# A change to a kernel

A Trainium2 kernel in raw Bass. Each change is traced through the code before it is run; then its result is given, and at the end why.

## The inputs

From the reference program:

~~~python
D_MODEL = 1024
BATCH = 1
SEQ = 1024
DEPTH = 1
DEC_BATCH = 8
DEC_SEQ = 1
PAST_LEN = 1024
PAGE_SIZE = 128
MIX_WIDTH = D_MODEL
HEAD_DIM = 64
CONV_A_WIDTH = MIX_WIDTH // 4
CONV_A_KERNEL = 31
H_DELTA = (3 * MIX_WIDTH) // (8 * HEAD_DIM)
H_FOX = (3 * MIX_WIDTH) // (8 * HEAD_DIM)
DELTA_WIDTH = H_DELTA * HEAD_DIM
FOX_WIDTH = H_FOX * HEAD_DIM
SHORT_CONV = 4
DELTA_CHUNK = 64
Q_BLOCK = 128
FORGET_BIAS_INIT = 2.0
D_FF = ((-(-8 * D_MODEL // 3) + 255) // 256) * 256
SPLITS = [
    CONV_A_WIDTH,
    2 * CONV_A_WIDTH,
    2 * CONV_A_WIDTH + 3 * DELTA_WIDTH,
    2 * CONV_A_WIDTH + 4 * DELTA_WIDTH,
    2 * CONV_A_WIDTH + 4 * DELTA_WIDTH + H_DELTA,
    2 * CONV_A_WIDTH + 4 * DELTA_WIDTH + 2 * H_DELTA,
    2 * CONV_A_WIDTH + 4 * DELTA_WIDTH + 2 * H_DELTA + 3 * FOX_WIDTH,
]
N_IN = SPLITS[-1] + H_FOX
kernel_name = 'hymba_conformer_gdn_fox_step'
~~~

The reference program's inputs, by name, type and shape:

~~~text
x_prompt: float32 [1, 1024, 1024]
x_sample: float32 [8, 1, 1024]
cache_k: float32 [1, 80, 128, 6, 64]
cache_v: float32 [1, 80, 128, 6, 64]
cache_logf: float32 [1, 80, 128, 6]
page_table: int32 [8, 8]
state_conv_a: float32 [1, 8, 30, 256]
state_conv_b: float32 [1, 8, 3, 1152]
state_delta: float32 [1, 8, 6, 64, 64]
w_in: float32 [1, 1024, 3218]
conv_a_w: float32 [1, 31, 256]
conv_a_b: float32 [1, 256]
ln_a_g: float32 [1, 256]
ln_a_b: float32 [1, 256]
conv_b_w: float32 [1, 4, 1152]
a_log: float32 [1, 6]
dt_bias: float32 [1, 6]
norm_b_g: float32 [1, 64]
f_bias: float32 [1, 6]
w_out: float32 [1, 1024, 1024]
g_pre_mix: float32 [1, 1024]
g_post_mix: float32 [1, 1024]
g_pre_ffn: float32 [1, 1024]
g_post_ffn: float32 [1, 1024]
w_gate: float32 [1, 1024, 2816]
w_up: float32 [1, 1024, 2816]
w_down: float32 [1, 2816, 1024]
~~~

## The kernel

This version passes the check below. Parts that the changes do not touch are left out, as marked.

~~~python
from contextlib import ExitStack
import concourse.bass as bass
import numpy as np
from concourse import mybir
F32 = mybir.dt.float32
F32R = mybir.dt.float32r
I32 = mybir.dt.int32
ALU = mybir.AluOpType
ACT = mybir.ActivationFunctionType
AX_X = mybir.AxisListType.X
P = 128
D = 1024
SEQ = 1024
NS = 8
T = SEQ + NS
KD = D // P
NG = 3
TG = T // NG
NT = 12
TT = T // NT
HD = 64
H = 6
PAIRS = H // 2
DW = H * HD
CA = 256
KA = 31
# ... lines 27 to 29 left out
NC = SEQ // P
PAGE = 128
NPAGE = 8
# ... lines 33 to 41 left out
T_A, T_GATE, T_QB, T_KB, T_VB, T_Z, T_QC, T_KC = 0, 2, 4, 7, 10, 13, 16, 19
# ... lines 43 to 46 left out
G_PRE_MIX, G_POST_MIX, G_PRE_FFN, G_POST_FFN, CONV_A_B, LN_G, LN_B, CONV_A_W = 0, 8, 16, 24, 32, 34, 36, 38
# ... lines 48 to 51 left out
O_CONST = BASE
O_VTOK = O_CONST + 16640
O_PROJ = O_VTOK + 9 * NV * 4 + 24
O_H = O_PROJ + NPROJ * T * 4
O_W = O_H + 2 * KD * T * 4
O_END = 229344
COLS = KD * T * 4
O_FOX = O_END - 3 * NS * NPAGE * H * 4 - 1024
# ... lines 60 to 72 left out
def semaphores(nc, ctx, *names):
    got = [nc.alloc_semaphore(n) for n in names]
    ctx.own.extend(got)
    return got
# ... lines 77 to 86 left out
    m.ident = put("ident", [P, P])
# ... lines 88 to 115 left out
    at = nc.alloc_sbuf_tensor_at
# ... lines 117 to 133 left out
    at = nc.alloc_sbuf_tensor_at
# ... lines 135 to 147 left out
    at = nc.alloc_sbuf_tensor_at
# ... lines 149 to 172 left out
        src = m.rows_dram[e, :, c].unsqueeze(0).broadcast_to([HD, 2, 2 * PAIRS * HD])
# ... lines 174 to 177 left out
class RowNorm:
    def __init__(self, nc, ctx, tag, off):
        at = nc.alloc_sbuf_tensor_at
        self.sums, self.mean, self.root, self.work = [
            at(f"{tag}_{t}", [P, NC + 1], F32, offset=off + n * 64) for n, t in enumerate(("sums", "mean", "root", "work"))]
        self.squared, self.with_eps, self.rooted, self.inverted, self.chain = semaphores(
            nc, ctx, *[f"{tag}_{n}" for n in ("squared", "with_eps", "rooted", "inverted", "chain")])
        self.steps = 0
    def square(self, act, src, junk, c, n):
        act.activation(junk, src, ACT.Square, accum_out=self.sums[0:n, c:c + 1]).then_inc(self.squared, 1)
    def take_root(self, act, batch, c, n, count=1):
        act.wait_ge(self.with_eps, batch + 1)
        act.activation(self.root[0:n, c:c + count], self.mean[0:n, c:c + count], ACT.Sqrt).then_inc(self.rooted, 1)
    def take_mean(self, dve, c, n, count=1, seen=None):
        dve.wait_ge(self.squared, c + count if seen is None else seen)
        dve.tensor_scalar(self.mean[0:n, c:c + count], self.sums[0:n, c:c + count], 1.0 / D, RMS_EPS, ALU.mult,
                          ALU.add).then_inc(self.with_eps, 1)
    def invert(self, dve, batch, c, n, count=1):
        r, w, mean = [t[0:n, c:c + count] for t in (self.root, self.work, self.mean)]
        def step(instruction):
            instruction.then_inc(self.chain, 1)
            self.steps += 1
            dve.wait_ge(self.chain, self.steps)
        dve.wait_ge(self.rooted, batch + 1)
        step(dve.reciprocal(r, r))
        if count == 1:
            step(dve.tensor_scalar(w, r, r, mean, ALU.mult, ALU.mult))
            step(dve.tensor_scalar(w, w, -0.5, 1.5, ALU.mult, ALU.add))
            dve.tensor_scalar(r, r, w, None, ALU.mult).then_inc(self.inverted, 1)
            return
        step(dve.tensor_tensor(w, r, r, ALU.mult))
        step(dve.tensor_tensor(w, w, mean, ALU.mult))
        step(dve.tensor_scalar(w, w, -0.5, 1.5, ALU.mult, ALU.add))
        dve.tensor_tensor(r, r, w, ALU.mult).then_inc(self.inverted, 1)
    def factor(self, c, n):
        return self.root[0:n, c:c + 1]
# ... lines 214 to 223 left out
def inverse_root(dve, step, small, rooted):
    dve.wait_ge(rooted, 1)
    step(dve.reciprocal(small[:, 1], small[:, 1]))
    step(dve.tensor_tensor(small[:, 2], small[:, 1], small[:, 1], ALU.mult))
    step(dve.tensor_tensor(small[:, 2], small[:, 2], small[:, 0], ALU.mult))
    step(dve.tensor_scalar(small[:, 2], small[:, 2], -0.5, 1.5, ALU.mult, ALU.add))
    return dve.tensor_tensor(small[:, 1], small[:, 1], small[:, 2], ALU.mult)
class WeightRing:
    def __init__(self, nc, ctx, tag, off):
        at = nc.alloc_sbuf_tensor_at
# ... lines 234 to 239 left out
        at = nc.alloc_sbuf_tensor_at
        tiles = NC + 1
        rows_of = lambda c: P if c < NC else NS
# ... lines 243 to 264 left out
        x_in = semaphores(nc, ctx, *[f"x_in{n}" for n in range(4)])
# ... lines 266 to 320 left out
                def square(c):
                    n = rows_of(c)
                    act.wait_ge(x_in[c % 4], 16 * (c // 4 + 1))
                    if c >= 3:
                        act.wait_ge(turned, c - 2)
                    norm.square(act, x[c % 4][0:n], xs[c % 3][0:n], c, n)
                    norm.take_root(act, c, c, n)
# ... lines 328 to 442 left out
def project_and_convolve(nc, m, h_hi, h_lo, begun):
    with Phase(nc) as ctx:
        at = nc.alloc_sbuf_tensor_at
# ... lines 446 to 467 left out
        of_tile = lambda t: O_PROJ + t * T * 4
        in_z = Place(of_tile(T_Z), of_tile(T_QC))
# ... lines 470 to 476 left out
        sa_rows = in_k("sa_rows", [4 * (KA - 1), 2, CA])
        tap_a = in_k("tap_a", [P, NS, KA - 1])
# ... lines 479 to 489 stand in the diff
        in_a.at = of_tile(T_A) + 4608
        own_scored = in_a("own_scored", [NS, DW])
        neg_c = in_a("neg_c", [P, H, NC])
        cum_rows = in_a("cum_rows", [H * NC, 3, P])
        root_a = at("pc_root_a", [NG * 32, TG], F32, offset=O_FOX + NS * NPAGE * H * 4)
        root_a_hl = at("pc_root_a_hl", [NG * 32, TG], F32R, offset=O_FOX + NS * NPAGE * H * 4)
        work_a = at("pc_work_a", [NG * 32, TG], F32, offset=in_a.at - 3 * P * 4)
# ... lines 497 to 514 left out
        u = pad[:, :, KA - 1:]
        sq_a = pad[:, :, 0:T]
# ... lines 517 to 528 stand in the diff
        k_stored = semaphores(nc, ctx, *[f"pc_k_stored{b0}" for b0 in range(2)])
        args, exps, ones, logs, gates_done, later_summed, own_done, k_own_stored, gates_stored, head_cut = semaphores(
            nc, ctx, *["gt_" + n for n in ("args", "exps", "ones", "logs", "done", "later_summed", "own_done", "k_own_stored", "stored", "head_cut")])
        cum_exps, beta_exp_done = semaphores(nc, ctx, "gt_cum_exps", "gt_beta_exp")
        (first_kept, first_argued, first_decayed, first_scaled, first_q_exp, first_qd, first_lower, first_qk, first_chosen,
         first_t_done) = semaphores(nc, ctx, *["d0_" + n for n in (
# ... lines 535 to 537 left out
        group = lambda g: slice(g * TG, (g + 1) * TG)
# ... lines 539 to 569 left out
        number = {what: n for n, what in enumerate(side_work)}
# ... lines 571 to 579 left out
        with nc.Block() as block:
            @block.sync
            def _(sp):
                for n in range(2):
                    sp.dma_start(sa_rows[:, n], m.state_conv_a[0, n * 4:(n + 1) * 4].rearrange(
                        "b w c -> (b w) c")).then_inc(states_in, 16)
                sp.dma_start(sb_rows[:], m.state_conv_b[0].rearrange("b w c -> (b w) c")).then_inc(states_in, 16)
                sp.dma_start(m.o_conv_a_s[0, :, 0:KA - 2], m.state_conv_a[0, :, 1:KA - 1]).then_inc(stored, 16)
                sp.dma_start(m.o_conv_b_s[0, :, 0:KB - 2], m.state_conv_b[0, :, 1:KB - 1]).then_inc(stored, 16)
                sp.dma_start(m.o_v_p[0, 0].rearrange("(c p) h d -> p c (h d)", p=P), m.vtok[:, 0:NC, 0:DW]).then_inc(
                    stored, 16)
# ... lines 591 to 596 stand in the diff
# ... lines 597 to 614 left out
            def _(pool):
# ... lines 616 to 630 left out
# ... lines 631 to 636 stand in the diff
                pool.wait_ge(filled, number["k_rows", 1, 0] + 1)
                wait_emptied(pool, number["cums",])
# ... lines 639 to 648 left out
                turned = m.d_tt0[:, 1]
# ... lines 650 to 655 left out
            def _(pe):
                def fill(n):
# ... lines 658 to 691 left out
                    elif kind == "b_rows":
                        g, = what
                        pe.wait_ge(b_raw, 3 * g + 3)
                        for j in range(3):
# ... lines 696 to 705 stand in the diff
                        for c in range(4):
                            last = pe.transpose(bank[:, c * P:(c + 1) * P],
                                                m.proj[:, T_KC + j, (4 * b0 + c) * P:(4 * b0 + c + 1) * P], m.ident[:])
                    elif kind == "mean":
                        g, = what
                        pe.wait_ge(a_conv, 2 * KA)
# ... lines 712 to 721 left out
                    elif kind == "a_spread":
                        g, = what
                        rows = slice(g * 32, (g + 1) * 32)
# ... lines 725 to 792 left out
            def _(act):
# ... lines 794 to 798 left out
                def take(s):
                    act.wait_ge(multiplied, s + 1)
                    t = order[s]
                    to, bank = grouped(u[:, t] if t < T_GATE else m.proj[:, t]), main[s % 2][:, :, 0:TG]
# ... lines 803 to 822 left out
                def out_rows(j, b0):
# ... lines 824 to 827 left out
# ... lines 828 to 835 stand in the diff
                        :, 4 * b0:4 * b0 + 4, j * P:(j + 1) * P], k_rows[b0][:]).then_inc(k_stored[b0], 16)
                def conv_rows(g):
                    bank = empty("b_rows", g)
                    act.copy(b_rows[:, g * DW:(g + 1) * DW], bank[0:KB - 1 + NS, 0:DW]).then_inc(emptied_act, 1)
# ... lines 840 to 852 left out
                for s in range(1, N):
# ... lines 854 to 870 left out
                    if s == 5:
                        act.wait_ge(gates_done, 1)
                        act.copy(a_rows[:], empty("a_rows")[0:KA - 1 + NS, 0:CA]).then_inc(emptied_act, 1)
                    if s - 1 in CONV:
                        silu(s - 1 - CONV[0])
                    if s == 8:
# ... lines 877 to 883 stand in the diff
                        act.wait_ge(sel_in, 16)
                        act.copy(sel_hl[:], sel_rows[:]).then_inc(sel_cut, 1)
                    if s == 13:
                        wait_emptied(act, number["b_rows", 2])
# ... lines 888 to 929 left out
            def _(dve):
# ... lines 931 to 978 left out
                def empty(*what):
                    n = number[what]
                    dve.wait_ge(filled, n + 1)
                    return side[n % 2]
                def sums(j):
                    bank = empty("sums", j)[0:NG * 32, 0:TG]
# ... lines 985 to 1000 stand in the diff
                    dve.scalar_tensor_tensor(out=part_of, in0=part_of, scalar=SCALE if j < 3 else 1.0,
                                             in1=empty("spread", j, g)[:, 0:TG], op0=ALU.mult, op1=ALU.mult).then_inc(
                                                 emptied_dve, 1)
# ... lines 1004 to 1032 left out
                for s in range(1, N):
# ... lines 1034 to 1081 left out
                    elif s == 4:
# ... lines 1083 to 1093 stand in the diff
                    elif s == 13:
# ... lines 1095 to 1120 left out
                    if s == 19:
# ... lines 1122 to 1124 left out
                        dve.wait_ge(a_rooted, 1)
                        step(dve.reciprocal(root_a[:], root_a[:]))
                        dve.tensor_scalar(work_a[:], sums_a, 1.0 / CA, LN_EPS, ALU.mult, ALU.add).then_inc(emptied_dve, 1)
                        wait_emptied(dve, number["a_sums",])
                        step(dve.tensor_tensor(work_a[:], work_a[:], root_a[:], ALU.mult))
# ... lines 1130 to 1136 stand in the diff
                        step(dve.tensor_tensor(own_scored[:], own_k_rows[:], m.fs_q_rows[:], ALU.mult))
# ... lines 1138 to 1156 left out
        at = nc.alloc_sbuf_tensor_at
# ... lines 1158 to 1184 left out
        rows = [m.first_rows, m.d_second_rows]
# ... lines 1186 to 1619 left out
        at = nc.alloc_sbuf_tensor_at
# ... lines 1621 to 1641 left out
        rows = put("rows", [P, DW])
# ... lines 1643 to 1659 left out
        small = put("small", [P, 3, (NC + 1) * H])
# ... lines 1661 to 1684 left out
        wide = lambda g: slice(g * 512, (g + 1) * 512)
# ... lines 1686 to 2247 left out
def mix_and_feed(nc, m):
    with Phase(nc) as ctx:
        at = nc.alloc_sbuf_tensor_at
        tiles = NC + 1
        chunk_at = (NC,) + tuple(range(NC))
        rows_of = lambda c: P if c < NC else NS
        tokens = lambda c: slice(c * P, c * P + rows_of(c))
        rows_at = lambda p: rows_of(chunk_at[p])
        tokens_at = lambda p: tokens(chunk_at[p])
        group = lambda g: slice(g * TG, (g + 1) * TG)
# ... lines 2258 to 2260 left out
        KH = KD // 2
        BLOCK = KH * TH * 4
        STAT = KH * P * 4
        near, next_to, mid, far = O_PROJ, O_PROJ + COLS, O_PROJ + 2 * COLS, O_H + COLS
        x = [at(f"mo_x{s}", [P, D], F32, offset=O_VTOK + s * 4096) for s in range(2)]
        mix_g = at("mo_mix_g", [P, D], F32, offset=O_VTOK + 8192)
        post = RowNorm(nc, ctx, "mo_post", O_VTOK + 12288)
        pre = RowNorm(nc, ctx, "mo_pre", O_VTOK + 12288 + 256)
# ... lines 2269 to 2271 left out
        buf = [at(f"mo_buf{s}", [P, D], F32, offset=mid + 8192 + s * 4096) for s in range(2)]
        h2 = at("h2", [P, KD, T], F32, offset=O_H)
        h2_lo = at("h2_lo", [P, KD, T], F32R, offset=O_H)
        o_hi, o_raw, o_lo, o_in, o_hi_cut, o_lo_cut = m.o_hi, m.o_raw, m.o_lo, m.o_in, m.o_hi_cut, m.o_lo_cut
        low, high = slice(0, KH), slice(KH, KD)
# ... lines 2277 to 2287 left out
        w_hi = [at(f"ff_w_hi{s}", [P, KH, P], F32R, offset=near + 2 * s * STAT) for s in range(4)]
        w_lo = [at(f"ff_w_lo{s}", [P, KH, P], F32R, offset=near + (2 * s + 1) * STAT) for s in range(4)]
        off = near + 8 * STAT + 8192
# ... lines 2291 to 2296 stand in the diff
        sums = [at(f"ff_sum{n}", [P, KH, P], F32, offset=mid + n * STAT) for n in range(4)]
# ... lines 2298 to 2332 left out
        ff_g = at("ff_g", [P, D], F32, offset=O_VTOK + 4096)
        ps = m.ps
        bank = lambda b: ps[:, b]
# ... lines 2336 to 2342 stand in the diff
        tasks = [(0, 1), (1, 1), (0, 2), (1, 2), (0, 6), (0, 7), (0, 5), (1, 7), (0, 4), (0, 3), (1, 6), (1, 5), (1, 4),
# ... lines 2344 to 2386 left out
        (mix_g_in, ff_g_in, y_hi_cut, y_lo_cut, mixed, scaled, x1_done, h_done, turned, h2_done,
         own_hi_cut, own_lo_cut, t13_done, tail_done, t2_done, t4_done, moving_hi, moving_lo, b22_lo_cut) = semaphores(
            nc, ctx, *["mo_" + n for n in (
                "mix_g_in", "ff_g_in", "y_hi_cut", "y_lo_cut", "mixed", "scaled", "x1_done",
                "h_done", "turned", "h2_done", "own_hi_cut", "own_lo_cut", "t13_done", "tail_done", "t2_done", "t4_done",
# ... lines 2392 to 2397 stand in the diff
         summed_dve, stored, t_summed, t_stored, s3_done, s2_done, s1_sum_done, s4_done, last_hi_cut, last_lo_cut, copied,
         u3_summed, c22_summed) = semaphores(
# ... lines 2400 to 2411 left out
        g2 = m.cols_a[:, G_PRE_FFN:G_PRE_FFN + KD]
# ... lines 2413 to 2430 left out
        with nc.Block() as block:
# ... lines 2432 to 2440 stand in the diff
                    for f in range(2):
# ... lines 2442 to 2472 left out
                    sp.dma_start(m_raw[s][:], m.ops_dram[OPERAND[j // pairs], k]).then_inc(step_in[s], 16)
# ... lines 2474 to 2493 stand in the diff
                    store_hidden(i - 1)
# ... lines 2495 to 2534 left out
            def _(pool):
# ... lines 2536 to 2559 left out
                def operand_sums(i):
# ... lines 2561 to 2568 left out
                    pool.wait_ge(t_summed, 4 * i + 1)
# ... lines 2570 to 2581 stand in the diff
                weight_sums(0, 1)
# ... lines 2583 to 2600 left out
            @block.scalar
# ... lines 2602 to 2615 stand in the diff
                    act.wait_ge(w_in[u % 2], 32 * (u // 2 + 1))
# ... lines 2617 to 2663 left out
                def square(t):
                    n = rows_of(end_order[t])
                    act.wait_ge(end_turned, t + 1)
                    if t >= 2:
                        act.wait_ge(end.squared, t - 1)
                    if t == LAST_TWO[1]:
                        act.wait_ge(end_scaled, t)
                    end.square(act, ps[0:n, end_banks(t)], halves(junk[t % 2][0:n]), end_order[t], n)
                def take_root(batch):
                    c0, count, _ = batches[batch]
                    end.take_root(act, batch, c0, P, count)
                cut_y(1)
                for k in m.o_first[1:]:
                    act.wait_ge(o_in[k], 16)
                    act.copy(o_hi[:, k], o_raw[k][:]).then_inc(o_hi_cut, 1)
# ... lines 2679 to 2709 stand in the diff
# ... lines 2710 to 2765 left out
            def _(dve):
                def cut_y(p):
# ... lines 2768 to 2770 left out
                    dve.tensor_tensor(y_lo[:, blocks, tokens_at(p)], m.yT[:, blocks, tokens_at(p)],
# ... lines 2772 to 2778 stand in the diff
                    c = chunk_at[p]
                    cols = slice(c * P, min((c + 1) * P, TH))
# ... lines 2781 to 2920 left out
                dve.memset(end.sums[:], 1.0).then_inc(sums_set, 1)
                dve.memset(end_eps[:], RMS_EPS).then_inc(sums_set, 1)
                cut_y(1)
                for n, k in enumerate(m.o_first[1:], 1):
# ... lines 2925 to 2959 stand in the diff
                dve.tensor_tensor(t2[:, :, tail], h2[:, high, other(tail)], h2[:, low, tail], ALU.subtract).then_inc(
# ... lines 2961 to 3034 left out
            def _(pe):
                def mix(p):
# ... lines 3037 to 3051 stand in the diff
                                part = slice(s * 512, (s + 1) * 512)
                                last = pe.matmul(into[:, part], a, b[:, part], start=(step == 0 and i == 0),
                                                 stop=(step == KD - 1 and i == 2))
# ... lines 3055 to 3076 stand in the diff
                            pe.wait_ge(c11_hidden, u // 2)
                    elif n == 2:
# ... lines 3079 to 3092 stand in the diff
                            pe.wait_ge(c21_done, u)
# ... lines 3094 to 3165 left out
                def end_turn(t):
# ... lines 3167 to 3175 left out
                    for k in range(KD):
# ... lines 3177 to 3186 stand in the diff
                product(3)
# ... lines 3188 to 3206 left out
def program(nc, m):
    at = nc.alloc_sbuf_tensor_at
    m.x1_dram = nc.dram_tensor("x1_rows", [T, D], F32).ap()
# ... lines 3210 to 3212 left out
    m.rows_dram = nc.dram_tensor("delta_rows", [2, 2, NC, 2 * PAIRS * HD], F32).ap()
# ... lines 3214 to 3234 left out
def tables():
# ... lines 3236 to 3255 left out
    t[11, :, HD + 2] = np.where(part == 0, 1, np.where(part == 16, -1, 0))
    t[11, :, HD + 3] = part == 16
# ... lines 3258 to 3267 stand in the diff
    (m.x_prompt, m.x_sample, m.cache_k, m.cache_v, m.cache_logf, m.page_table, m.state_conv_a, m.state_conv_b,
# ... lines 3269 to 3280 left out
def kernel(**inputs):
# ... lines 3282 to 3296 left out
    outs = [nc.dram_tensor(f"out_{i}_dram", shape, _mybir.dt.float32, kind="ExternalOutput").ap()
# ... lines 3298 to 3301 left out
~~~

## The check

Each version is built for the chip and then run in the instruction-level simulator with its race detector on. The run must end, and the outputs must be finite and agree with the reference within bounds. A version can fail by a data race, a semaphore race, a deadlock, NaN or inf, wrong values, a read of memory that it has not written, or a refusal by the build. The simulator fills memory that was never written with NaN and refuses most reads of bytes that still belong to an earlier tile.

## Change 1, to the kernel above

~~~diff
--- before.py
+++ after.py
@@ -479,11 +479,15 @@
         tap_b = in_k("tap_b", [P, 9, NS, KB - 1])
         sb_rows = at("pc_sb_rows", [NS * (KB - 1), 3 * DW], F32, offset=of_tile(T_KC))
         b_rows = at("pc_b_rows", [KB - 1 + NS, 3 * DW], F32, offset=of_tile(T_KC))
-        sel_rows = at("pc_sel_rows", [NG * 32, H, P], F32, offset=of_tile(T_KC) + 4608)
-        sel_hl = at("pc_sel_hl", [NG * 32, H, P], F32R, offset=of_tile(T_KC) + 4608)
-        small = at("pc_small", [NG * 32, 3, TG], F32, offset=of_tile(T_KC + 2))
-        inv_hl = at("pc_inv_hl", [NG * 32, TG], F32R, offset=of_tile(T_KC + 2) + TG * 4)
-        assert 4608 + H * P * 4 <= 2 * T * 4 and 4608 >= 3 * DW * 4 and 3 * TG * 4 <= T * 4
+        sel_rows = at("pc_sel_rows", [P, H, P], F32, offset=of_tile(T_A))
+        sel_hl = at("pc_sel_hl", [P, H, P], F32R, offset=of_tile(T_A))
+        inv_hl = at("pc_inv_hl", [P, T], F32R, offset=of_tile(T_KC) + 4608)
+        head_sum = at("pc_head_sum", [NG * 32, TG], F32, offset=of_tile(T_KC) + 8736)
+        head_inv = at("pc_head_inv", [NG * 32, TG], F32, offset=of_tile(T_KC) + 10112)
+        head_inv_hi = at("pc_head_inv_hi", [NG * 32, TG], F32R, offset=of_tile(T_KC) + 10112)
+        head_work = in_z("head_work", [NG * 32, TG])
+        assert H * P * 4 <= 4 * (2 * NS * (KA - 1) + NS * NPAGE * H) and 4608 >= 3 * DW * 4 and 4608 + T * 4 <= 8736
+        assert 10112 + TG * 4 <= 3 * T * 4
         in_a = Place(of_tile(T_A), of_tile(T_GATE))
         sa = in_a("sa", [P, 2, NS, KA - 1])
         later = in_a("later", [P, NS, NPAGE, H])
@@ -517,12 +521,12 @@
         main = [ctx.enter_context(nc.psum_tensor(f"pc_main{s}", [P, NG, 512], F32)) for s in range(2)]
         side = [ctx.enter_context(nc.psum_tensor(f"pc_side{s}", [P, 512], F32)) for s in range(2)]
         (w_hi, w_lo, multiplied, act_out, conv_links, b_conv, b_raw, silu_done, squared, u_done, zeroed, a_conv,
-         a_samples, b_samples, states_in, sum_rooted, sum_inverted, a_squared, a_rooted,
+         a_samples, b_samples, states_in, sum_rooted, a_squared, a_rooted,
          a_inverted, a_centred, a_scaled, filled, emptied_dve, emptied_act, chain, stored, a_stored, b_stored) = semaphores(
              nc, ctx, *["pc_" + n for n in (
                  "w_hi", "w_lo", "multiplied", "act_out", "conv_links", "b_conv", "b_raw", "silu_done", "squared", "u_done",
                  "zeroed", "a_conv", "a_samples", "b_samples", "states_in",
-                 "sum_rooted", "sum_inverted", "a_squared", "a_rooted", "a_inverted", "a_centred", "a_scaled",
+                 "sum_rooted", "a_squared", "a_rooted", "a_inverted", "a_centred", "a_scaled",
                  "filled", "emptied_dve", "emptied_act", "chain", "stored", "a_stored", "b_stored")])
         picks_set, sel_in, sel_cut, ones_cut, inv_cut = semaphores(
             nc, ctx, *["pc_" + n for n in ("picks_set", "sel_in", "sel_cut", "ones_cut", "inv_cut")])
@@ -591,6 +595,7 @@
                 sp.dma_start(m.o_v_s[0, :, 0].rearrange("b h d -> b (h d)"), m.vtok[0:NS, NC, 0:DW]).then_inc(
                     stored, 16)
                 sp.wait_ge(filled, number["sums", 5] + 1)
+                sp.wait_ge(a_samples, 2)
                 sp.dma_start(sel_rows[:], m.head_table).then_inc(sel_in, 16)
                 wait_emptied(sp, number["c_rows",])
                 sp.dma_start(m.c_dram[:], cum_rows[:, 0]).then_inc(m.c_stored, 16)
@@ -631,6 +636,8 @@
                 wait_emptied(pool, number["a_rows",])
                 pool.dma_start(m.o_conv_a_p[0, 0], a_rows[0:KA - 1]).then_inc(a_stored, 16)
                 pool.dma_start(m.o_conv_a_s[0, :, KA - 2], a_rows[KA - 1:KA - 1 + NS]).then_inc(a_stored, 16)
+                pool.wait_ge(filled, number["sums", 5] + 1)
+                pool.memset(inv_hl[:].bitcast(F32), 0.0).then_inc(zeroed, 1)
                 over_t = lambda v: v.unsqueeze(2).broadcast_to([P, 2 * PAIRS, HD])
                 over_n = lambda v: v.unsqueeze(1).broadcast_to([P, 2 * PAIRS, HD])
                 pool.wait_ge(m.rows_in[0], 32)
@@ -696,10 +703,9 @@
                             last = pe.transpose(bank[0:KB - 1 + NS, j * P:(j + 1) * P], raw_b[:, 3 * g + j], m.ident[:])
                     elif kind == "spread":
                         j, g = what
-                        rows = slice(g * 32, (g + 1) * 32)
                         pe.wait_ge(sel_cut, 1)
-                        pe.wait_ge(inv_cut, 1)
-                        last = pe.matmul(bank[:, 0:TG], sel_hl[rows, j], inv_hl[rows], start=True, stop=True)
+                        pe.wait_ge(inv_cut, NG)
+                        last = pe.matmul(bank[:, 0:TG], sel_hl[:, j], inv_hl[:, group(g)], start=True, stop=True)
                     elif kind == "k_rows":
                         j, b0 = what
                         wait_taken(pe, KEYS[j])
@@ -828,8 +834,7 @@
                     elif n == 0:
                         act.wait_ge(a_stored, 32)
                     else:
-                        act.wait_ge(a_samples, 2)
-                        act.wait_ge(filled, number["page_bias",] + 1)
+                        act.wait_ge(filled, number["spread", 5, NG - 1] + 1)
                     act.copy(k_rows[b0][:].rearrange("p c n -> p (c n)"), bank[:]).then_inc(emptied_act, 1)
                     wait_emptied(act, number["k_rows", j, b0])
                     act.dma_start(m.o_k_p[0, 0].rearrange("(c p) h d -> p c (h d)", p=P)[
@@ -877,7 +882,7 @@
                         act.copy(flat(m.fs_logf[:]), empty("page_bias")[:, 0:NS * NPAGE * H]).then_inc(emptied_act, 1)
                     if s == 11:
                         wait_emptied(act, number["sums", 5])
-                        act.activation(small[:, 1], small[:, 0], ACT.Sqrt).then_inc(sum_rooted, 1)
+                        act.activation(head_inv[:], head_sum[:], ACT.Sqrt).then_inc(sum_rooted, 1)
                     if s in (11, 12, 13):
                         conv_rows(s - 11)
                     if s == 12:
@@ -985,16 +990,23 @@
                     if j == 0:
                         dve.wait_ge(a_samples, 2)
                         dve.wait_ge(b_samples, 2)
-                        dve.tensor_scalar(small[:, 0], bank, 1e-6, None, ALU.add).then_inc(emptied_dve, 1)
+                        dve.tensor_scalar(head_sum[:], bank, 1e-6, None, ALU.add).then_inc(emptied_dve, 1)
                     else:
                         wait_emptied(dve, number["sums", j - 1])
-                        dve.tensor_tensor(small[:, 0], small[:, 0], bank, ALU.add).then_inc(emptied_dve, 1)
-                def high_low(value, work, to, sign):
+                        dve.tensor_tensor(head_sum[:], head_sum[:], bank, ALU.add).then_inc(emptied_dve, 1)
+                def invert(value, inverse, work):
+                    step(dve.reciprocal(inverse, inverse))
+                    step(dve.tensor_tensor(work, inverse, inverse, ALU.mult))
+                    step(dve.tensor_tensor(work, work, value, ALU.mult))
+                    step(dve.tensor_scalar(work, work, -0.5, 1.5, ALU.mult, ALU.add))
+                    step(dve.tensor_tensor(inverse, inverse, work, ALU.mult))
+                def high_low(value, work, high, sign, outs, signal):
                     signs = [m.hl_signs[0:NG * 32, n:n + 1] for n in (sign, sign + 1)]
                     step(dve.tensor_scalar(work, value, signs[1], None, ALU.mult))
-                    step(dve.tensor_copy(to, value))
-                    return dve.scalar_tensor_tensor(out=to, in0=to.bitcast(F32), scalar=signs[0], in1=work, op0=ALU.mult,
-                                                    op1=ALU.add)
+                    step(dve.tensor_copy(high, value))
+                    for rows, out in outs:
+                        dve.scalar_tensor_tensor(out=out, in0=high[rows].bitcast(F32), scalar=signs[0][rows],
+                                                 in1=work[rows], op0=ALU.mult, op1=ALU.add).then_inc(signal, 1)
                 def normalise(n):
                     j, g = divmod(n, NG)
                     part_of = m.proj[:, T_QB + j, group(g)]
@@ -1083,11 +1095,13 @@
                         tap_some(5)
                     elif s == 11:
                         tap_some(1)
-                        inverse_root(dve, step, small, sum_rooted).then_inc(sum_inverted, 1)
+                        dve.wait_ge(sum_rooted, 1)
+                        invert(head_sum[:], head_inv[:], head_work[:])
                         tap_some(2)
                     elif s == 12:
-                        dve.wait_ge(sum_inverted, 1)
-                        high_low(small[:, 1], small[:, 2], inv_hl[:], 0).then_inc(inv_cut, 1)
+                        dve.wait_ge(zeroed, 2)
+                        high_low(head_inv[:], head_work[:], head_inv_hi[:], 0, [
+                            (slice(g * 32, (g + 1) * 32), inv_hl[g * 32:(g + 1) * 32, group(g)]) for g in range(NG)], inv_cut)
                         tap_some(3)
                     elif 5 <= s <= 12:
                         tap_some(3)
@@ -1130,7 +1144,7 @@
                         step(dve.tensor_tensor(work_a[:], work_a[:], root_a[:], ALU.mult))
                         step(dve.tensor_scalar(work_a[:], work_a[:], -0.5, 1.5, ALU.mult, ALU.add))
                         step(dve.tensor_tensor(root_a[:], root_a[:], work_a[:], ALU.mult))
-                        high_low(root_a[:], work_a[:], root_a_hl[:], 2).then_inc(a_inverted, 1)
+                        high_low(root_a[:], work_a[:], root_a_hl[:], 2, [(slice(0, NG * 32), root_a_hl[:])], a_inverted)
                     if s == 20:
                         wait_emptied(dve, number["own_k",])
                         wait_emptied(dve, number["own_q",])
@@ -2291,6 +2305,10 @@
         quarter = [P, 2, TQ]
         s1 = [at(f"ff_s1_{s}", quarter, F32, offset=off + s * 2080) for s in range(2)]
         sample_rows = at("mo_sample_rows", [NS, D], F32, offset=off)
+        sample_x = at("mo_sample_x", [NS, D], F32, offset=near + 6 * STAT)
+        sample_junk = at("mo_sample_junk", [NS, D], F32, offset=near + 4 * STAT)
+        post_s = RowNorm(nc, ctx, "mo_post_s", O_VTOK + 12288 + 832)
+        pre_s = RowNorm(nc, ctx, "mo_pre_s", O_VTOK + 12288 + 832 + 256)
         u2 = at("ff_u2", quarter, F32, offset=off + 2 * 2080)
         u3 = at("ff_u3", quarter, F32, offset=off + 3 * 2080)
         assert off + 4 * 2080 <= next_to
@@ -2336,7 +2354,6 @@
         rows_banks = lambda p: slice(2, 4) if p % 2 == 0 else slice(0, 2)
         turn_banks = lambda p: slice(6, 8) if p % 2 == 0 and p < tiles - 1 else slice(4, 6)
         wide = lambda b, n: ps[0:n, b].rearrange("p b n -> p (b n)")
-        rows_out = lambda p: sample_rows[:] if p == 0 else wide(rows_banks(p), rows_at(p))
         halves = lambda t: t.rearrange("p (a n) -> p a n", a=2)
         columns = lambda b: ps[:, b].rearrange("p b (k t) -> p (b k) t", k=4)
         end_banks = lambda t: slice(4 + 2 * (t % 2), 6 + 2 * (t % 2))
@@ -2392,6 +2409,8 @@
                 "moving_hi", "moving_lo", "b22_lo_cut")])
         x_in = semaphores(nc, ctx, *[f"mo_x_in{s}" for s in range(2)])
         x1_stored = semaphores(nc, ctx, *[f"mo_x1_stored{s}" for s in range(2)])
+        s_taken, s_x_in, s_scaled, s_x1_done, s_x1_stored, s_h_done, s_turned, s_h2_done = semaphores(
+            nc, ctx, *["mo_s_" + n for n in ("taken", "x_in", "scaled", "x1_done", "x1_stored", "h_done", "turned", "h2_done")])
         early_summed = nc.alloc_semaphore("ff_early_summed")
         (sum_ready, w_hi_cut, w_lo_cut, multiplied, s1_done, u2_done, u3_done, c11_gated, c11_hidden, c22_done, c21_done,
          c12_done, gated, hidden, step_hi, step_lo, down_done, added, end_turned, end_scaled, sums_set, summed_pool,
@@ -2432,9 +2451,7 @@
             @block.sync
             def _(sp):
                 def load_x(p):
-                    c = chunk_at[p]
-                    src = m.x_prompt[0, c * P:(c + 1) * P] if c < NC else m.x_sample[:, 0]
-                    sp.dma_start(x[p % 2][0:rows_of(c)], src).then_inc(x_in[p % 2], 16)
+                    sp.dma_start(x[p % 2][:], m.x_prompt[0, tokens_at(p)]).then_inc(x_in[p % 2], 16)
                 def load_w(u):
                     if u >= 2:
                         sp.wait_ge(w_lo_cut, place[u - 2, 3] + 1)
@@ -2474,20 +2491,25 @@
                 for k in m.o_first[4:]:
                     sp.dma_start(o_raw[k][:], m.w_out[0, k * P:(k + 1) * P]).then_inc(o_in[k], 16)
                 sp.dma_start(mix_g[:], m.g_post_mix[0:1, :].to_broadcast([P, D])).then_inc(mix_g_in, 16)
-                load_x(0)
                 load_x(1)
+                sp.dma_start(sample_x[:], m.x_sample[:, 0]).then_inc(s_x_in, 16)
+                load_x(2)
                 load_w(0)
                 load_w(1)
-                for p in range(tiles):
-                    sp.wait_ge(x1_done, p + 1)
-                    sp.dma_start(m.x1_dram[tokens_at(p)], x[p % 2][0:rows_at(p)]).then_inc(x1_stored[p % 2], 16)
+                for p in range(1, tiles):
+                    sp.wait_ge(x1_done, p)
+                    sp.dma_start(m.x1_dram[tokens_at(p)], x[p % 2][:]).then_inc(x1_stored[p % 2], 16)
                     if p + 2 < tiles:
-                        sp.wait_ge(x1_stored[p % 2], 16 * (p // 2 + 1))
-                        sp.wait_ge(h_done, p + 1)
+                        sp.wait_ge(x1_stored[p % 2], 16 * ((p + 1) // 2))
+                        sp.wait_ge(h_done, p)
                         load_x(p + 2)
+                    if p == 2:
+                        sp.wait_ge(s_x1_done, 1)
+                        sp.dma_start(m.x1_dram[SEQ:T], sample_x[:]).then_inc(s_x1_stored, 16)
                 for s in range(2):
-                    sp.wait_ge(x1_stored[s], 16 * len(range(s, tiles, 2)))
-                sp.wait_ge(h_done, tiles)
+                    sp.wait_ge(x1_stored[s], 16 * (tiles // 2))
+                sp.wait_ge(s_x1_stored, 16)
+                sp.wait_ge(h_done, tiles - 1)
                 for i in range(1, pairs):
                     load_w(2 * i)
                     load_w(2 * i + 1)
@@ -2570,12 +2592,12 @@
                     pool.tensor_tensor(t2_sum, b22, t1, ALU.subtract).then_inc(t_summed, 1)
                     pool.wait_ge(t_summed, 4 * i + 3)
                     pool.tensor_tensor(t4, t2_sum, b21, ALU.subtract).then_inc(t_summed, 1)
-                pool.wait_ge(h2_done, 7)
+                pool.wait_ge(h2_done, 6)
                 pool.wait_ge(own_lo_cut, 5)
                 low_differences(0)
-                pool.wait_ge(mixed, tiles)
+                pool.wait_ge(mixed, tiles - 1)
                 weight_sums(0, 0)
-                pool.wait_ge(h2_done, 8)
+                pool.wait_ge(h2_done, 7)
                 pool.wait_ge(w_in[1], 32)
                 pool.tensor_tensor(early_sum[:], raw[1][:, 0, low], raw[1][:, 1, low], ALU.subtract).then_inc(early_summed, 1)
                 low_differences(1)
@@ -2602,14 +2624,14 @@
             def _(act):
                 def cut_y(p):
                     n = rows_at(p)
-                    if p >= 2:
-                        act.wait_ge(mixed, p - 1)
+                    if p >= 3:
+                        act.wait_ge(mixed, p - 2)
                     blocks = slice(KD - 1, KD) if p == 1 else slice(0, KD)
                     act.copy(y_hi[p % 2][:, blocks, 0:n], m.yT[:, blocks, tokens_at(p)]).then_inc(y_hi_cut, 1)
                 def cut_own(p):
                     c = chunk_at[p]
                     cols = slice(c * P, min((c + 1) * P, TH))
-                    act.wait_ge(h2_done, p + 1)
+                    act.wait_ge(h2_done, p)
                     act.copy(own_hi[:, :, cols], h2[:, :, cols]).then_inc(own_hi_cut, 1)
                 def cut_w(q):
                     u, n = tasks[q]
@@ -2679,31 +2701,41 @@
                     if k == m.o_early[-1]:
                         for g in range(4):
                             last = act.copy(sample_rows[:, g * 256:(g + 1) * 256], ps[g * 32:g * 32 + NS, 3, 0:256])
-                        last.then_inc(mixed, 1)
+                        last.then_inc(s_taken, 1)
                 cut_y(2)
-                for p in range(tiles):
-                    n = rows_at(p)
-                    act.wait_ge(mixed, p + 1)
-                    post.square(act, rows_out(p), buf[p % 2][0:n], p, n)
-                    post.take_root(act, p, p, n)
-                    if 3 <= p + 2 < tiles:
+                act.wait_ge(s_taken, 1)
+                post_s.square(act, sample_rows[:], sample_junk[:], 0, NS)
+                post_s.take_root(act, 0, 0, NS)
+                for p in range(1, tiles):
+                    q = p - 1
+                    act.wait_ge(mixed, p)
+                    post.square(act, wide(rows_banks(p), P), buf[p % 2][:], q, P)
+                    post.take_root(act, q, q, P)
+                    if p + 2 < tiles:
                         cut_y(p + 2)
+                    if p == 2:
+                        act.wait_ge(s_x1_done, 1)
+                        pre_s.square(act, sample_x[:], sample_junk[:], 0, NS)
+                        pre_s.take_root(act, 0, 0, NS)
+                    if p == 3:
+                        act.wait_ge(pre_s.inverted, 1)
+                        act.mul(sample_rows[:], sample_x[:], pre_s.factor(0, NS)).then_inc(s_h_done, 1)
                     if p == tiles - 1:
                         keep_first(0)
-                    act.wait_ge(x1_done, p + 1)
-                    pre.square(act, x[p % 2][0:n], buf[p % 2][0:n], p, n)
-                    pre.take_root(act, p, p, n)
+                    act.wait_ge(x1_done, p)
+                    pre.square(act, x[p % 2][:], buf[p % 2][:], q, P)
+                    pre.take_root(act, q, q, P)
                     if p == tiles - 1:
                         keep_first(1)
-                    act.wait_ge(pre.inverted, p + 1)
-                    act.mul(buf[p % 2][0:n], x[p % 2][0:n], pre.factor(p, n)).then_inc(h_done, 1)
+                    act.wait_ge(pre.inverted, p)
+                    act.mul(buf[p % 2][:], x[p % 2][:], pre.factor(q, P)).then_inc(h_done, 1)
                     if 2 <= p <= 6:
                         cut_own(p - 1)
                     if p in (4, 5, 6, 7):
                         cut_w(p - 4)
                 cut_w(4)
                 act.wait_ge(t2_done, 1)
-                act.wait_ge(mixed, tiles)
+                act.wait_ge(mixed, tiles - 1)
                 moving_part(t2_hi[:, :, early], t2[:, :, early])
                 act.wait_ge(t13_done, 4)
                 moving_part(t3_hi[:, :, early], h2[:, low, other(early)])
@@ -2772,7 +2804,7 @@
                                       y_hi[p % 2][:, blocks, 0:n].bitcast(F32), ALU.subtract).then_inc(y_lo_cut, 1)
                 def turn(p):
                     n = rows_at(p)
-                    dve.wait_ge(turned, p + 1)
+                    dve.wait_ge(turned, p)
                     dve.tensor_tensor(h2[:, :, tokens_at(p)], columns(turn_banks(p))[:, :, 0:n],
                                       g2.unsqueeze(2).broadcast_to([P, KD, n]), ALU.mult).then_inc(h2_done, 1)
                 def cut_own(p):
@@ -2925,35 +2957,52 @@
                     dve.wait_ge(o_hi_cut, n + 1)
                     dve.tensor_tensor(o_lo[k][:], o_raw[k][:], o_hi[:, k].bitcast(F32), ALU.subtract).then_inc(o_lo_cut, 1)
                 cut_y(2)
+                post_s.take_mean(dve, 0, NS)
+                post_s.invert(dve, 0, 0, NS)
                 dve.wait_ge(mix_g_in, 16)
-                for p in range(tiles):
-                    n = rows_at(p)
-                    post.take_mean(dve, p, n)
-                    post.invert(dve, p, p, n)
-                    dve.wait_ge(post.inverted, p + 1)
-                    dve.scalar_tensor_tensor(out=buf[p % 2][0:n], in0=rows_out(p), scalar=post.factor(p, n),
-                                             in1=mix_g[0:n], op0=ALU.mult, op1=ALU.mult).then_inc(scaled, 1)
-                    dve.wait_ge(scaled, p + 1)
-                    dve.wait_ge(x_in[p % 2], 16 * (p // 2 + 1))
-                    dve.tensor_tensor(x[p % 2][0:n], x[p % 2][0:n], buf[p % 2][0:n], ALU.add).then_inc(x1_done, 1)
-                    if p >= 1:
+                for p in range(1, tiles):
+                    q = p - 1
+                    post.take_mean(dve, q, P)
+                    post.invert(dve, q, q, P)
+                    dve.wait_ge(post.inverted, p)
+                    dve.scalar_tensor_tensor(out=buf[p % 2][:], in0=wide(rows_banks(p), P), scalar=post.factor(q, P),
+                                             in1=mix_g[:], op0=ALU.mult, op1=ALU.mult).then_inc(scaled, 1)
+                    dve.wait_ge(scaled, p)
+                    dve.wait_ge(x_in[p % 2], 16 * ((p + 1) // 2))
+                    dve.tensor_tensor(x[p % 2][:], x[p % 2][:], buf[p % 2][:], ALU.add).then_inc(x1_done, 1)
+                    if p >= 2:
                         turn(p - 1)
-                    if 3 <= p + 2 < tiles:
+                    if p == 4:
+                        dve.wait_ge(s_turned, 1)
+                        dve.tensor_tensor(h2[:, :, SEQ:T], columns(slice(6, 8))[:, :, 0:NS],
+                                          g2.unsqueeze(2).broadcast_to([P, KD, NS]), ALU.mult).then_inc(s_h2_done, 1)
+                    if p + 2 < tiles:
                         cut_y(p + 2)
-                    pre.take_mean(dve, p, n)
-                    pre.invert(dve, p, p, n)
+                    pre.take_mean(dve, q, P)
+                    pre.invert(dve, q, q, P)
+                    if p == 1:
+                        dve.wait_ge(post_s.inverted, 1)
+                        dve.scalar_tensor_tensor(out=sample_rows[:], in0=sample_rows[:], scalar=post_s.factor(0, NS),
+                                                 in1=mix_g[0:NS], op0=ALU.mult, op1=ALU.mult).then_inc(s_scaled, 1)
+                        dve.wait_ge(s_scaled, 1)
+                        dve.wait_ge(s_x_in, 16)
+                        dve.tensor_tensor(sample_x[:], sample_x[:], sample_rows[:], ALU.add).then_inc(s_x1_done, 1)
+                    if p == 2:
+                        pre_s.take_mean(dve, 0, NS)
+                        pre_s.invert(dve, 0, 0, NS)
                     if 2 <= p <= 6:
                         cut_own(p - 1)
                     if p in (4, 5, 6, 7):
                         cut_w(p - 4)
                 dve.wait_ge(t13_done, 3)
-                dve.wait_ge(mixed, tiles)
+                dve.wait_ge(mixed, tiles - 1)
                 dve.tensor_tensor(t2[:, :, early], h2[:, high, other(early)], h2[:, low, early], ALU.subtract).then_inc(
                     t2_done, 1)
                 cut_w(4)
                 turn(tiles - 1)
                 moving_part(1, t2_lo[:, :, early], t2[:, :, early], t2_hi[:, :, early])
-                dve.wait_ge(h2_done, tiles)
+                dve.wait_ge(h2_done, tiles - 1)
+                dve.wait_ge(s_h2_done, 1)
                 dve.tensor_tensor(h2[:, low, tail], h2[:, low, other(tail)], h2[:, low, tail], ALU.subtract).then_inc(
                     tail_done, 1)
                 dve.wait_ge(tail_done, 1)
@@ -3037,15 +3086,16 @@
                     n = rows_at(p)
                     if p >= 2:
                         pe.wait_ge(y_lo_cut, p)
-                    if p >= 2:
-                        pe.wait_ge(scaled, p - 1)
+                    if p == 2:
+                        pe.wait_ge(s_taken, 1)
+                    elif p >= 3:
+                        pe.wait_ge(scaled, p - 2)
                     into = wide(rows_banks(p), n)
                     for step, k in enumerate(m.o_first):
                         if p == 1:
                             pe.wait_ge(o_lo_cut, step + 1)
                         if p == 1 and step == KD - 1:
                             pe.wait_ge(y_lo_cut, 1)
-                            pe.wait_ge(mixed, 1)
                         hi, lo = y_hi[p % 2][:, k, 0:n], y_lo[:, k, tokens_at(p)]
                         for i, (a, b) in enumerate(((hi, o_hi[:, k]), (hi, o_lo[k][:]), (lo, o_hi[:, k]))):
                             for s in range(2):
@@ -3055,22 +3105,31 @@
                     last.then_inc(mixed, 1)
                 def turn(p):
                     n = rows_at(p)
-                    pe.wait_ge(h_done, p + 1)
+                    pe.wait_ge(h_done, p)
                     if p == tiles - 1:
-                        pe.wait_ge(h2_done, p)
-                    elif p >= 2:
                         pe.wait_ge(h2_done, p - 1)
+                    elif p >= 3:
+                        pe.wait_ge(h2_done, p - 2)
+                    if p == 4:
+                        pe.wait_ge(s_h2_done, 1)
                     for k in range(KD):
                         last = pe.transpose(columns(turn_banks(p))[:, k, 0:n], buf[p % 2][0:n, k * P:(k + 1) * P],
                                             m.ident[0:n, 0:n])
                     last.then_inc(turned, 1)
+                def turn_samples():
+                    pe.wait_ge(s_h_done, 1)
+                    pe.wait_ge(h2_done, 2)
+                    for k in range(KD):
+                        last = pe.transpose(columns(slice(6, 8))[:, k, 0:NS], sample_rows[:, k * P:(k + 1) * P],
+                                            m.ident[0:NS, 0:NS])
+                    last.then_inc(s_turned, 1)
                 def wait_banks(u, n):
                     if n == 1:
                         if u == 0:
-                            pe.wait_ge(scaled, tiles - 1)
+                            pe.wait_ge(scaled, tiles - 2)
                             pe.wait_ge(own_lo_cut, 5)
                         elif u == 1:
-                            pe.wait_ge(h2_done, tiles - 2)
+                            pe.wait_ge(h2_done, tiles - 3)
                         elif u == 2 or u % 2 == 1:
                             pe.wait_ge(c11_gated, (u + 1) // 2)
                         else:
@@ -3079,14 +3138,14 @@
                         pe.wait_ge(s1_done, u + 1)
                     elif n == 6:
                         if u == 0:
-                            pe.wait_ge(scaled, tiles)
+                            pe.wait_ge(scaled, tiles - 1)
                         elif u <= 2:
                             pe.wait_ge(c21_done, u)
                         else:
                             pe.wait_ge(u2_done, u)
                     elif n == 7:
                         if u == 0:
-                            pe.wait_ge(h2_done, tiles)
+                            pe.wait_ge(h2_done, tiles - 1)
                         elif u <= 2:
                             pe.wait_ge(u2_done, u)
                         else:
@@ -3177,10 +3236,12 @@
                         last = pe.transpose(ps[0:n, end_banks(t)].rearrange("p b n -> p (b n)")[:, k * P:(k + 1) * P],
                                             acc[:, k, tokens(c)], m.ident[:])
                     last.then_inc(end_turned, 1)
-                for p in range(tiles):
-                    if p >= 1:
-                        mix(p)
+                for p in range(1, tiles):
+                    mix(p)
+                    if p >= 2:
                         turn(p - 1)
+                    if p == 4:
+                        turn_samples()
                 for q in range(3):
                     product(q)
                 turn(tiles - 1)
@@ -3258,10 +3319,10 @@
     t[10, :, HD:] = np.where(n >= j, 0, NEG)
     return t
 def head_table():
-    t = np.zeros((NG * 32, H, P), np.float32)
+    t = np.zeros((P, H, P), np.float32)
     for j in range(H):
         for e in range(2):
-            t[2 * j + e::16, j, e * HD:(e + 1) * HD] = 1
+            t[2 * j + e:NG * 32:16, j, e * HD:(e + 1) * HD] = 1
     return t
 def build(nc, ins, outs):
     m = Mem()
~~~

### Trace

1. The diff, in order.
- Layout: `sel_rows`/`sel_hl` move to `of_tile(T_A)`. `inv_hl` becomes [P, T]. `head_sum`, `head_inv` and `head_inv_hi` replace `small`, and `head_work` goes in `in_z`.
- `sum_inverted` is dropped. SP waits `a_samples`. Pool zeroes `inv_hl` and raises `zeroed`.
- `spread` contracts over 128 rows and waits `inv_cut` for NG. The `k_rows` wait changes.
- `invert` is added and `high_low` is rewritten. The `root_a` call changes with them.
- `mo_sample_x`, `mo_sample_junk`, `post_s`, `pre_s` and eight `s_` semaphores are added.
- SP, ACT, DVE and PE take the eight samples out of the p loop. The counts of `mixed`, `scaled`, `h_done`, `turned` and `h2_done` drop by one.
- `head_table` grows to 128 rows.

2. Head layout in bytes. T = 1032 and TG = 344. `inv_hl` covers 4608..8736 of `T_KC`, `head_sum` 8736..10112, and `head_inv` 10112..11488, under 12384. `sel_rows` takes 3072 bytes, over `sa` (1920) and part of `later` (1536). Could `sa` still be read when the table arrives? `sp.wait_ge(a_samples, 2)` closes that. For `later`, the guard is `filled` reaching `sums 5`. The position of `page_bias` in `side_work` is left out, but ACT empties it at s == 8 and roots the sums at s == 11, so it comes earlier.

3. Pool memset. Could it hit tap data still in use? It waits for `sums 5`. Filling that requires earlier sums to be emptied, and DVE waits `a_samples` and `b_samples` before j = 0. `dve.wait_ge(zeroed, 2)` needs exactly one earlier increment. The earlier one stands in left-out lines, so this remains unverified. The following Pool waits (`rows_in[0]`, `k_rows`, `cums`) concern still later work, so no new circular wait shows.

4. Spread arithmetic. `high_low` writes three blocks: rows 0:32 at columns 0:344, rows 32:64 at 344:688, rows 64:96 at 688:1032. All else in `inv_hl` is zero, including rows 96:128. `t[2 * j + e:NG * 32:16]` selects the high and low rows of every group, and the zeros remove the other groups. Each of the three writes raises `inv_cut`, so `inv_cut >= NG` is exact. The operands of each write start in the same quadrant. The `root_a` call gives one increment as before. `step` waits precede the readers of `work` and `high`.

5. `k_rows[1]` now waits for `spread 5,2`, after which `sel_hl` is dead. That also implies `a_samples`, through SP and `sel_cut`. Whether `k_rows 0,1` precedes that spread in `side_work` is left out, and no finding rests on it.

6. Main loop counts. At p = 1, `mixed` = 1, q = 0 and `squared` >= 1. DVE waits `scaled` 1 and `x_in[1]` 16*((1+1)//2) = 16. At p = 4, `x_in[0]` needs 16*2 = 32, from loads 2 and 4. At p = 8, `x_in[0]` needs 64, from loads 2, 4, 6, 8. The final SP waits need 64 each, from four stores per slot. `mix(3)` waits `scaled` 1, for banks 0:2 read at p = 1. `turn(8)` waits `h2_done` 7, for banks 4:6 of turn 7. All agree.

7. Removed waits. Without `mixed` for p = 2, can `cut_y(2)` overwrite `y_hi[0]` while PE reads it? PE first reads `y_hi[0]` in `mix(2)`, which waits `y_lo_cut` 2, and that follows `cut_y(2)`, so no PE read is under way. `mix(2)` into banks 2:4 waits `s_taken`. `mix(1)` uses banks 0 and 1, which are not the sample bank. Closed.

8. Sample chain. DVE p = 1 sets `s_x1_done`. ACT p = 2 squares `sample_x`. DVE p = 2 inverts. ACT p = 3 writes `sample_rows`. PE p = 4 transposes into banks 6:8 after `h2_done` 2. DVE p = 4 then writes h2 columns SEQ:T, and `turn(4)` waits `s_h2_done`. No cycle appears: each awaited value comes from an earlier or parallel loop stage.

9. New bytes. STAT = 4*128*4 = 2048. `sample_x` is 4096 bytes at `near + 6 * STAT`. That is exactly `w_hi[3]` (6*STAT) and `w_lo[3]` (7*STAT), on partitions 0..7. `sample_junk` is `w_hi[2]` and `w_lo[2]`. Who still accesses these when `cut_w` writes them? The first four cuts run at p = 4, 5, 6, 7 over four slots; slot 3 belongs to q = 3 at p = 7 if slots rotate. The slot expression is left out, but four cuts precede the products that could free a slot, so slot 3 is filled within them.

10. Junk first. ACT's last write of it, at p = 2, is followed by `pre_s.squared`, which DVE's `take_mean` awaits before its own cuts. That closes. For compute readers of `sample_x`, ACT's `mul` leads to `s_h_done`, `turn_samples` and `s_turned`, which DVE awaits at p = 4. That closes too.

11. DMA reader: `sp.dma_start(m.x1_dram[SEQ:T], sample_x[:]).then_inc(s_x1_stored, 16)`. It reads `sample_x` until `s_x1_stored` reaches 16. The only printed wait for this new semaphore is `sp.wait_ge(s_x1_stored, 16)`, after the SP loop. Could the cuts depend on it? `cut_w` waits `w_in[u % 2]`; for tasks 0..3, u is 0 or 1, so 32 suffices, and both loads were issued before the loop. Later loads follow the SP wait, but also follow `h_done` 8, which ACT reaches only at p = 8, after its cut at p = 7. So the first cut of slot 3, at p = 7, cannot inherit the wait.

12. Could an `x_in` of a later SP load imply that the store ended? `load_x(5)` and later loads are issued after it on the same queue, and DVE waits for them. The Trainium skill's page on DMA: Bandwidth & Descriptors states that completion is not FIFO per issuing engine, and that only the full 16 means that all data landed. The `x1_stored` waits are on other semaphores. Nothing orders the store's read of `sample_x` before ACT's write of `w_hi[3]` or DVE's write of `w_lo[3]`. The ordinary tiles do have such a guard before reuse: `sp.wait_ge(x1_stored[p % 2], 16 * ((p + 1) // 2))`.

13. Remaining. Norm scratch ends at O_VTOK + 12288 + 1344 = 13632. Whether `end` or its epsilon touches +832 is left out. The pool counts 6 and 7 match the shifted `h2_done`. `sample_rows` is overwritten by `s1` only after the products, behind `turn_samples` on PE.

14. Weighing. The arithmetic and counts hold. The one fault that follows from printed lines is the unordered pair on the bytes of `sample_x`: a DMA read issued at SP's p = 2 against weight cuts around p = 7. Its time gap is large, so wrong values are unlikely, but a detector based on ordering should report it. The left-out placements and the queue treatment keep some doubt. A data race is forecast.

Verdict before the run: it fails with a data race (chance of passing: 36 in 100).

### Result

The version deadlocked.

~~~text
DeadlockException: Deadlock detected!
simulate(): machine quiescent with 45 timeline(s) still parked — deadlock:
  core 0 I-11802: parked on SemWait { wait: SyncWait { sync_type: semaphore, id: 149, ant_name: Some("mo_h_done"), wait_mode: sem_ge_imm, wait_value: Some(2), wait_reg: None }, receive_overhead_ns: 0 }
  core 0 I-12261: parked on SemWait { wait: SyncWait { sync_type: semaphore, id: 151, ant_name: Some("mo_h2_done"), wait_mode: sem_ge_imm, wait_value: Some(6), wait_reg: None }, receive_overhead_ns: 8 }
  core 0 I-12711: parked on SemWait { wait: SyncWait { sync_type: semaphore, id: 138, ant_name: Some("mo_pre_s_with_eps"), wait_mode: sem_ge_imm, wait_value: Some(1), wait_reg: None }, receive_overhead_ns: 8 }
[cut]
~~~

## Trying a fix

The message, which is cut, shows `mo_pre_s_with_eps` parked below 1, `mo_h_done` below 2 and `mo_h2_done` below 6. At p == 2 ACT runs `pre_s.take_root`, whose wait needs DVE's `pre_s.take_mean`. DVE places that call after `pre.take_mean(dve, q, P)`, which with q = 1 waits for `pre.squared` 2. ACT raises that count only in the `pre.square` that follows its sample block. Each engine thus waits for the other; `h_done` stays at 1, and Pool's wait for 6 starves. The change's added sample blocks stand in opposite order on the two engines. A repair must give both engines one order. Moving the DVE block ahead of `pre.take_mean` does so, leaving ACT untouched. The `post_s` blocks and the other printed sample waits agree in order.

~~~diff
--- before.py
+++ after.py
@@ -2979,4 +2979,7 @@
                     if p + 2 < tiles:
                         cut_y(p + 2)
+                    if p == 2:
+                        pre_s.take_mean(dve, 0, NS)
+                        pre_s.invert(dve, 0, 0, NS)
                     pre.take_mean(dve, q, P)
                     pre.invert(dve, q, q, P)
@@ -2988,7 +2991,4 @@
                         dve.wait_ge(s_x_in, 16)
                         dve.tensor_tensor(sample_x[:], sample_x[:], sample_rows[:], ALU.add).then_inc(s_x1_done, 1)
-                    if p == 2:
-                        pre_s.take_mean(dve, 0, NS)
-                        pre_s.invert(dve, 0, 0, NS)
                     if 2 <= p <= 6:
                         cut_own(p - 1)
~~~

ACT can square the samples after DVE's p = 1 work, and DVE now supplies the mean before it asks for `pre.squared` 2. ACT then roots, squares the main tile and continues, so the cycle is gone. No count or byte changes. A second fault may have been hidden: the store from `sample_x` against the later weight cuts, though the full-width `load_x(5)` behind it likely orders its read, or an overlap in left-out placements. Passing is somewhat more likely than not. Chance of passing: 70 in 100.

The patched version passed the check.

The pass confirms the circular wait as the cause; the patched version was not run on a chip. The patch cures it and leaves the change whole. DVE's main mean at p = 2 now stands behind the whole sample inversion, although the early `pre_s.take_mean` alone breaks the cycle. So a repair need not give both engines one order throughout, as the text before the run has it; it is enough that no cycle of waits is left. No further place to mend shows in the printed lines.

## Why change 1 failed

Each engine's stream issues in program order, so a wait blocks every later increment behind it, and two engines deadlock when each waits for an increment that stands behind the other's wait. The order of the calls is seen in the code. The Trainium skill's page "PSUM — Partial Sum Buffer" calls the ScalarE and VectorE queues strict FIFO, so a chip would hang too (not run). Before the change the samples were trip 0 of the one loop, so ACT and DVE met every norm in the same order.

The trace in hindsight. Step 8 went wrong. It closed with "No cycle appears: each awaited value comes from an earlier or parallel loop stage" after listing the sample chain alone. A parallel stage is not safe: on trip 2 it has to be interleaved with the main chain, and the crossed order stood in the printed code.

The conclusion of step 12, that nothing orders the store's read before the cuts, is false too, though its statement about completion order is right. Step 14 falls with it where it calls this pair the one fault that follows from printed lines. Within one ring, a later packet's write comes after an earlier packet's read, and the store only needs its reads of `sample_x` finished. By the page "DMA: Bandwidth & Descriptors", the store's 8 rows go to the lowest-numbered 8 engines, while `load_x(5)`, which follows it on SP with 128 partitions, uses all 16. DVE waits `x_in[1]` for 48 at p = 5, and ACT inherits this through `x1_done`, before the p = 7 cuts that step 9 placed on these bytes. The patched version keeps this store and its waits, and the check reported no race.

To carry over. When a side chain is threaded into a loop shared by two in-order engines, write both engines' waits and increments for the same trip in one interleaved list, including the main chain's; each chain can be sound alone while their orders cross.
